# A change to a kernel

A Trainium2 kernel in Tile. Each change is traced through the code before it is run; then its result is given, and at the end why.

## The inputs

From the reference program:

~~~python
D_MODEL = 1024
BATCH = 1
SEQ = 512
DEPTH = 2
HG_HEADS = 4
HG_DK = 128
HG_DV = 128
HG_CHUNK = 64
HG_QK = HG_HEADS * HG_DK
HG_W = HG_HEADS * HG_DV
SG_GROUPS = 4
SG_CHUNK = 128
SG_W = 512
SG_GW = SG_W // SG_GROUPS
AT_QHEADS = 8
AT_KVHEADS = 2
AT_HD = 64
AT_WINDOW = 128
AT_BLOCK = 128
AT_W = AT_QHEADS * AT_HD
AT_KVW = AT_KVHEADS * AT_HD
ROPE_THETA = 10000.0
N_BRANCH = 3
EPS = 1e-6
N_IN = 3 * HG_QK + 2 * HG_W + 3 * SG_W + 2 * AT_W + 2 * AT_KVW + N_BRANCH * D_MODEL
kernel_name = 'hybrid_hgrn2_gmlp_swa_gated_block'
_drawn_inputs = setup_inputs
def setup_inputs(seed: int = 0) -> dict:
    key = jax.random.key(seed)
    ks = jax.random.split(key, 16)
    f32 = jnp.float32
    nrm = lambda k, shape, scale: jax.random.normal(k, shape, f32) * scale
    return {
        'x': jax.random.normal(ks[0], (BATCH, SEQ, D_MODEL), f32),
        'w_in': nrm(ks[1], (DEPTH, D_MODEL, N_IN), D_MODEL ** -0.5),
        'norm_gain': 1.0 + nrm(ks[2], (DEPTH, D_MODEL), 0.02),
        'lb_logits': nrm(ks[3], (DEPTH, 2 * HG_QK), 1.0),
        'hg_norm_gain': 1.0 + nrm(ks[4], (DEPTH, HG_HEADS, HG_DV), 0.02),
        'sg_ln_gain': 1.0 + nrm(ks[5], (DEPTH, SG_W), 0.02),
        'sg_ln_bias': nrm(ks[6], (DEPTH, SG_W), 0.02),
        'w_spatial': nrm(ks[7], (DEPTH, SG_GROUPS, SG_CHUNK, SG_CHUNK), SG_CHUNK ** -0.5),
        'b_spatial': 1.0 + nrm(ks[8], (DEPTH, SG_GROUPS, SG_CHUNK), 0.02),
        'q_norm_gain': 1.0 + nrm(ks[9], (DEPTH, AT_HD), 0.02),
        'k_norm_gain': 1.0 + nrm(ks[10], (DEPTH, AT_HD), 0.02),
        'sink_logits': nrm(ks[11], (DEPTH, AT_QHEADS), 0.5),
        'w_branch_a': nrm(ks[12], (DEPTH, HG_W, D_MODEL), HG_W ** -0.5),
        'w_branch_b': nrm(ks[13], (DEPTH, SG_W, D_MODEL), SG_W ** -0.5),
        'w_branch_c': nrm(ks[14], (DEPTH, AT_W, D_MODEL), AT_W ** -0.5),
        'w_out': nrm(ks[15], (DEPTH, D_MODEL, D_MODEL), D_MODEL ** -0.5),
    }
def setup_inputs(seed=0):
    import zlib
    import numpy as np
    out = dict(_drawn_inputs(seed))
    spreads = {}
    factors = {'hg_norm_gain': 6.476,
     'sg_ln_gain': 8.0,
     'sg_ln_bias': 8.0,
     'b_spatial': 8.0,
     'q_norm_gain': 8.0,
     'k_norm_gain': 8.0,
     'sink_logits': 8.0}
    for name, (base, spread) in spreads.items():
        noise = np.random.default_rng([zlib.crc32(name.encode()), seed]).standard_normal(out[name].shape)
        drawn = base * np.exp(spread * noise) if base else spread * noise
        out[name] = __import__('jax').numpy.asarray(drawn.astype(out[name].dtype))
    for name, factor in factors.items():
        out[name] = (out[name] * factor).astype(out[name].dtype)
    return out
~~~

## The kernel

This version passes the check below. Parts that the changes do not touch are left out, as marked.

~~~python
import numpy as np
import concourse.bass as bass
from concourse import mybir
from concourse.masks import make_identity
F32 = mybir.dt.float32
F32R = mybir.dt.float32r
I32 = mybir.dt.int32
AF = mybir.ActivationFunctionType
ALU = mybir.AluOpType
AX = mybir.AxisListType.X
PSUM = bass.MemoryType.PSUM
P = 128
D = 1024
T = 512
L = 2
NT = T // P
KT = D // P
H = 4
EPS = 1e-6
NEG, MASKED = -3.0e38, -1.0e30
GC1 = 0.044715
GC2 = 2.0 * 0.7978845608028654
C_QA, C_FF, C_FB, C_IA, C_ZA = 0, 512, 1024, 1536, 2048
C_UB, C_VB, C_ZB = 2560, 3072, 3584
C_QC, C_KV, C_ZC = 4096, 4608, 4864
C_GA, C_GB, C_GC = 5376, 6400, 7424
R_BS, R_GQ, R_GQS, R_GK, R_GKS, R_SINK, R_LEN = 0, 512, 576, 640, 704, 768, 776
V_LB, V_HG, V_LNG, V_LNB, V_LEN = 0, 16, 24, 32, 40
MERGE = [0, 4, 1, 5, 2, 6, 3, 7]
def weight_plan():
    plan = []
    def nat(c):
        for i in range(4):
            plan.append(("n", c, i))
    nat(C_QC)
    for g in range(2):
        plan.append(("z", g))
    for i in range(2):
        plan.append(("k", C_KV, i))
    for g in range(2, 4):
        plan.append(("z", g))
    nat(C_IA)
    for h in range(H):
        for c in (C_QA, C_FF, C_FB, C_ZA):
            plan.append(("t", c + P * h))
        if h == 1:
            nat(C_VB)
        if h % 2 == 1:
            for g in (h - 1, h):
                plan.append(("t", C_UB + P * g))
                plan.append(("t", C_ZB + P * g))
    for br, cg in ((2, C_GC), (1, C_GB), (0, C_GA)):
        for n, j in enumerate(MERGE):
            plan.append(("t", cg + P * j))
            if n % 2 == 0:
                plan.append(("b", br, j, MERGE[n + 1]))
    for r, u in ((0, 0), (0, 1), (1, 1), (1, 0)):
        for i in range(2):
            plan.append(("o", u, 2 * r + i))
    return plan
PLAN = weight_plan()
NW = len(PLAN)
def operand_plan():
    ops = []
    for l in range(L):
        ops += [(l * NW + k, ()) for k in range(NW - 8)]
        x, y, z, w = ([l * NW + NW - 8 + 2 * q + i for i in range(2)] for q in range(4))
        ops += [(x[i], ()) for i in range(2)]
        ops += [(x[i], ((x[i], y[i]),)) for i in range(2)]
        ops += [(x[i], ((x[i], z[i]), (y[i], z[i]))) for i in range(2)]
        ops += [(z[i], ()) for i in range(2)]
        ops += [(w[i], ()) for i in range(2)]
        ops += [(y[i], ()) for i in range(2)]
        ops += [(x[i], ((x[i], w[i]),)) for i in range(2)]
    return ops
OPERANDS = operand_plan()
def pack_weights(w_in, wa, wb, wc, wo):
    out = np.empty((L * NW, P, 1024), w_in.dtype)
    for l in range(L):
        wi = w_in[l].reshape(KT, P, -1)
        wcp = wc[l].reshape(2, 4, 64, D).transpose(1, 0, 2, 3)
        br = [w.reshape(4, P, D) for w in (wa[l], wb[l], wcp)]
        w2 = wo[l].reshape(KT, P, D)
        for i, it in enumerate(PLAN):
            if it[0] == "t":
                blk = wi[:, :, it[1] : it[1] + P]
            elif it[0] == "z":
                g = C_ZC + it[1] * 64
                blk = np.concatenate([wi[:, :, g : g + 64], wi[:, :, g + 256 : g + 320]], axis=2)
            elif it[0] == "k":
                blk = wi[4 * it[2] : 4 * it[2] + 4, :, it[1] : it[1] + 256]
            elif it[0] == "n":
                blk = wi[2 * it[2] : 2 * it[2] + 2, :, it[1] : it[1] + 512]
            elif it[0] == "b":
                w = br[it[1]]
                blk = np.concatenate([w[:, :, c * P : (c + 1) * P] for c in it[2:]], axis=0)
            else:
                blk = w2[2 * it[2] : 2 * it[2] + 2, :, it[1] * 512 : it[1] * 512 + 512]
            out[l * NW + i] = blk.transpose(1, 0, 2).reshape(P, 1024)
    return out
def custom(tile, off, dims):
    a = tile[:]
    return bass.AP(a.tensor, a.offset + off, [list(a.ap[0])] + [list(d) for d in dims])
def hybrid_kernel(tc, x, wpk, brow, gainb, pvec, wsp, trig, amask, imask, out):
    nc = tc.nc
    from contextlib import ExitStack
    with ExitStack() as es:
        cp = es.enter_context(tc.tile_pool(name="const", bufs=1))
        wp = es.enter_context(tc.tile_pool(name="wts", bufs=4))
        sb = es.enter_context(tc.tile_pool(name="work", bufs=2))
        pp = es.enter_context(tc.tile_pool(name="psum", bufs=3, space=PSUM))
        dp = es.enter_context(tc.tile_pool(name="spill", bufs=1, space=bass.MemoryType.DRAM))
        build(nc, tc, cp, wp, sb, pp, dp, x, wpk, brow, gainb, pvec, wsp, trig, amask, imask, out)
N_RAW, N_HI, N_LO = 4, 5, 4
LAG, QLAG = 8, 11
N_M4, N_T2, N_PM, N_PS = 19, 7, 3, 5
def build(nc, tc, cp, wp, sb, pp, dp, x, wpk, brow, gainb, pvec, wsp, trig, amask, imask, out):
    V, S, G, E = nc.vector, nc.scalar, nc.gpsimd, nc.tensor
    cnt = [0]
    def nm(s):
        cnt[0] += 1
        return f"{s}_{cnt[0]}"
    def m4(shape=(P, 1024), dt=F32):
        return sb.tile(list(shape), dt, name=nm("m4"), tag="m4", bufs=N_M4)
    def t2(shape=(P, 512), dt=F32):
        return sb.tile(list(shape), dt, name=nm("t2"), tag="t2", bufs=N_T2)
    def small(n):
        return sb.tile([P, n], F32, name=nm("sm"), tag="small", bufs=24)
    def ps_main(shape=(P, 512)):
        return pp.tile(list(shape), F32, name=nm("pm"), tag="pm", bufs=N_PM)
    def ps_side(shape=(P, 512), dt=F32):
        return pp.tile(list(shape), dt, name=nm("ps"), tag="ps", bufs=N_PS)
    pin = tc.keep_in_program_order
    def free(ins):
        pass
    wstate = {"loaded": 0, "conv": 0}
    raws, his, los = {}, {}, {}
    def w_load_to(i):
        while wstate["loaded"] < min(i, L * NW):
            k = wstate["loaded"]
            if k % NW in range(NW - 8, NW - 4):
                t = m4()
            else:
                t = wp.tile([P, 1024], F32, name=nm("wr"), tag="wr", bufs=N_RAW)
            pin(nc.sync.dma_start(t, wpk[k]))
            raws[k] = t
            wstate["loaded"] += 1
    def raw(k):
        w_load_to(k + 1)
        return raws[k]
    def w_conv_to(i, order=free, eng=V):
        while wstate["conv"] < min(i, len(OPERANDS)):
            n = wstate["conv"]
            k, add = OPERANDS[n]
            for a, b in add:
                G.tensor_tensor(raw(a), raw(a), raw(b), ALU.add)
            r = raw(k)
            hi = wp.tile([P, 1024], F32R, name=nm("wh"), tag="wh", bufs=N_HI)
            lo = wp.tile([P, 1024], F32R, name=nm("wl"), tag="wl", bufs=N_LO)
            split(r, hi, lo, order, eng)
            his[n], los[n] = hi, lo
            wstate["conv"] += 1
    def split(src, hi_dst, lo_dst, order=free, eng=V):
        order(S.copy(hi_dst, src))
        order(eng.tensor_tensor(lo_dst, src, hi_dst.bitcast(F32), ALU.subtract))
    wi = [0]
    def w_next():
        i = wi[0]
        wi[0] += 1
        w_conv_to(i + 1)
        return his[i], los[i]
    def w_ahead(n, eng=V):
        w_conv_to(wi[0] + n, eng=eng)
        w_load_to(OPERANDS[min(wi[0] + n, len(OPERANDS) - 1)][0] + N_RAW)
    def x_tile(src, tb):
        t = m4()
        pin(nc.sync.dma_start(t, src[tb * P : (tb + 1) * P, :]))
        return t
    def load_gain(l):
        t = m4()
        pin(nc.sync.dma_start(t, gainb[l].partition_broadcast(P)))
        return t
    xt = [x_tile(x, 0)]
    gain = load_gain(0)
    w_load_to(1)
    xt.append(x_tile(x, 1))
    w_load_to(N_RAW)
    xt += [x_tile(x, tb) for tb in range(2, NT)]
    x1 = dp.tile([T, D], F32, name="x1")
    touch = small(1)
    V.memset(touch, 0.0)
    S.activation(touch, touch, AF.Sigmoid)
    ident = cp.tile([P, P], F32, name="ident")
    make_identity(nc, ident)
    ones = cp.tile([P, P], F32, name="ones")
    V.memset(ones, 1.0)
    warm = ps_side()
    for _ in range(24):
        E.matmul(warm[:, :P], ident, ident, start=True, stop=True)
    def rstd(ss, n, scale, order=free, small=small):
        v, y, a = small(n), small(n), small(n)
        order(V.tensor_scalar(v, ss, -0.5 * scale, -0.5 * EPS, ALU.mult, ALU.add))
        magic = float(0x5F3759DF - 0x40400000)
        order(V.tensor_scalar(y.bitcast(I32), v.bitcast(I32), -0.5, magic, ALU.mult, ALU.add))
        for _ in range(3):
            order(V.tensor_tensor(a, y, y, ALU.mult))
            order(V.tensor_tensor(a, a, v, ALU.mult))
            order(V.scalar_tensor_tensor(y, a, 1.5, y, ALU.add, ALU.mult))
        return y
    def rope_row(l):
        rr = cp.tile([P, R_LEN - R_GQ], F32, name=nm("rr"), tag="rr", bufs=1)
        pin(nc.sync.dma_start(rr, brow[l, R_GQ:].partition_broadcast(P)))
        return rr
    def rope_tables(rr, order=free):
        tabs = cp.tile([P, 4, NT, 64], F32, name=nm("tabs"), tag="tabs", bufs=1)
        for i in range(2):
            pin(nc.sync.dma_start(tabs[:, 2 * i : 2 * i + 2], trig))
        order(G.tensor_scalar_mul(rr[:, :P], rr[:, :P], 0.125))
        for i in range(4):
            gb = rr[:, 64 * i : 64 * i + 64].unsqueeze(1).broadcast_to((P, NT, 64))
            order(G.tensor_tensor(tabs[:, i], tabs[:, i], gb, ALU.mult))
        return tabs
    def gate_consts(l, eng):
        br = cp.tile([P, R_GQ], F32, name=nm("br"), tag="br", bufs=1)
        eng.dma_start(br, brow[l, :R_GQ].partition_broadcast(P))
        ws = cp.tile([P, 4, P], F32, name=nm("ws"), tag="ws", bufs=1)
        eng.dma_start(ws, wsp[l])
        return br, ws
    class Prelude:
        def __init__(self, gain):
            self.gain = gain
            self.xs = {}
            self.r = {}
            self.hth = sb.tile([P, KT, T], F32R, name=nm("hth"), tag="hth", bufs=1)
            self.htl = sb.tile([P, KT, T], F32R, name=nm("htl"), tag="htl", bufs=1)
        def squares(self, tbs, c0, c1, order=free):
            ss = small(len(tbs))
            for i, tb in enumerate(tbs):
                if tb not in self.xs:
                    self.xs[tb] = m4()
                order(S.activation(self.xs[tb][:, c0:c1], xt[tb][:, c0:c1], AF.Square, accum_out=ss[:, i : i + 1]))
            return ss
        def stats(self, tbs, ss, order=free):
            r = rstd(ss, len(tbs), 1.0 / D, order)
            for i, tb in enumerate(tbs):
                self.r[tb] = r[:, i : i + 1]
        def scale(self, tbs, order=free, c=slice(0, D)):
            for tb in tbs:
                order(
                    V.scalar_tensor_tensor(
                        self.xs[tb][:, c], xt[tb][:, c], self.r[tb], self.gain[:, c], ALU.mult, ALU.mult
                    )
                )
        def turn(self, tb, order=free, halves=range(2)):
            for half in halves:
                pt = ps_side((P, 4, P))
                for k in range(4):
                    kk = half * 4 + k
                    E.transpose(pt[:, k, :], self.xs[tb][:, kk * P : (kk + 1) * P], ident)
                ks, ts = slice(4 * half, 4 * half + 4), slice(tb * P, (tb + 1) * P)
                split(pt, self.hth[:, ks, ts], self.htl[:, ks, ts], order)
    pre = Prelude(gain)
    LO, HI = slice(0, 512), slice(512, D)
    pre.stats([0], pre.squares([0], 0, D, pin), pin)
    w_conv_to(1, pin, G)
    pre.scale([0], pin, LO)
    pre.scale([0], pin, HI)
    pre.turn(0, pin, [0])
    pre.turn(0, pin, [1])
    w_conv_to(2, pin, G)
    pre.stats([1], pre.squares([1], 0, D, pin), pin)
    pre.scale([1], pin, LO)
    pre.scale([1], pin, HI)
    pre.turn(1, pin)
    w_conv_to(3, pin)
    w_conv_to(4, pin, G)
    pre.stats([2, 3], pre.squares([2, 3], 0, D, pin), pin)
    rr = rope_row(0)
    am = cp.tile([P, 3 * P], F32, name="am")
    nc.sync.dma_start(am, amask)
    im = cp.tile([P, 5, 32], I32, name="im")
    nc.sync.dma_start(im, imask)
    pvc = cp.tile([P, V_LEN], F32, name="pvc")
    nc.sync.dma_start(pvc, pvec)
    lb = cp.tile([P, L, 8], F32, name="lb")
    oml = cp.tile([P, L, 8], F32, name="oml")
    def lower_bounds():
# ... lines 288 to 290 left out
        ex = cp.tile([P, L, 8], F32, name="ex")
# ... lines 292 to 306 left out
    IN_ORDER = [(kt, j) for kt in range(8) for j in range(3)]
    LATE_LOW = [
# ... lines 309 to 313 left out
    def nat_part(po, units, hth, htl, tb, passes, first, last):
        for n, (kt, j) in enumerate(passes):
            wh, wl = units[kt // 2]
            o = (kt % 2) * 512
            a = (htl if j == 1 else hth)(kt, tb)
            b = wl if j == 2 else wh
            E.matmul(
                po, a, b[:, o : o + 512], start=first and n == 0, stop=last and n == len(passes) - 1
            )
    def nat_block(units, hth, htl, tb, mid=None, passes=IN_ORDER):
        po = ps_main()
        nat_part(po, units, hth, htl, tb, passes[:12], True, False)
        if mid is not None:
            mid()
        nat_part(po, units, hth, htl, tb, passes[12:], False, True)
        return po
    def nat_two(units, hth, htl, tbs, between):
        po = [ps_main() for _ in tbs]
        for n, (i, u) in enumerate(((0, 0), (0, 1), (1, 0), (1, 1), (0, 2), (1, 2), (0, 3), (1, 3))):
            passes = [(2 * u + k, j) for j in range(3) for k in range(2)]
            nat_part(po[i], units, hth, htl, tbs[i], passes, u == 0, u == 3)
            if n < 7:
                between(n)
        return po
    def nat_pair(units, hth, htl, pair, mid=None):
        po = ps_main((P, 2, 256))
        for k in range(2):
            if k == 1 and mid is not None:
                mid()
            tb = 2 * pair + k
            for n, (kt, j) in enumerate(IN_ORDER):
                wh, wl = units[kt // 4]
                o = (kt % 4) * 256
                a = (htl if j == 1 else hth)(kt, tb)
                b = wl if j == 2 else wh
                E.matmul(po[:, k, :], a, b[:, o : o + 256], start=n == 0, stop=n == 23)
        return po
    def t_block(wh, wl, o, mvh, mvl, nk, mid=None):
        po = ps_main()
        n = 0
        for kt in range(nk):
            if kt == nk // 2 and mid is not None:
                mid()
            a = wh[:, o + kt * P : o + (kt + 1) * P]
            b = wl[:, o + kt * P : o + (kt + 1) * P]
            for s, m in ((a, mvh(kt)), (a, mvl(kt)), (b, mvh(kt))):
                E.matmul(po, s, m, start=n == 0, stop=n == 3 * nk - 1)
                n += 1
        return po
    sides = []
    timed = []
    credit = [0.0]
    turn = [0]
    WIDTH = 2
    def step(waiting):
        act = [g for g in sides[:WIDTH] if g not in waiting]
        if not act:
            return None
        turn[0] += 1
        g = act[turn[0] % len(act)]
        try:
            c = next(g)
        except StopIteration:
            sides.remove(g)
            return 0.0
        if c is None:
            waiting.append(g)
            return 0.0
        return c
    def run_timed():
        for g in list(timed):
            c = 0.0
            while c is not None:
                credit[0] -= c
                c = next(g, "end")
                if c == "end":
                    timed.remove(g)
                    c = None
    def advance(us):
        credit[0] += us
        waiting = []
        run_timed()
        while sides and credit[0] > 0:
            c = step(waiting)
            if c is None:
                break
            credit[0] -= c
        credit[0] = min(credit[0], 2.0 * us if sides else 0.0)
    def together(gens):
        gens = list(gens)
        while gens:
            cost = 0.0
            for g in list(gens):
                c = 0.0
                while c is not None:
                    cost += c
                    c = next(g, "end")
# ... lines 411 to 415 left out
    def flush(upto=()):
        while (sides or timed) and (not upto or any(u in sides + timed for u in upto)):
            run_timed()
            step([])
        credit[0] = min(credit[0], 0.0)
    tabs = []
    for l in range(L):
        more = l + 1 < L
        hth, htl = pre.hth, pre.htl
        hg = pvc[:, V_HG + 4 * l : V_HG + 4 * l + 4]
        lng = pvc[:, V_LNG + 4 * l : V_LNG + 4 * l + 4]
        lnb = pvc[:, V_LNB + 4 * l : V_LNB + 4 * l + 4]
        def hnat(t):
            return lambda kt, tb: t[:, kt, tb * P : (tb + 1) * P]
        def htok(t):
            return lambda kt: t[:, kt, :]
        hN = (hnat(hth), hnat(htl))
        hT = (htok(hth), htok(htl))
        def yget(ts):
            return lambda kt: ts[kt // 2][:, kt % 2, :]
        def ytiles():
            return [m4((P, 2, T), F32R) for _ in range(2)], [m4((P, 2, T), F32R) for _ in range(2)]
        def ysplit(y):
            yh, yl = ytiles()
            for i in range(2):
                split(y[i], yh[i], yl[i])
            return yh, yl
        def nat_units(handler, us, before=None, two=False, passes=IN_ORDER):
            un = [w_next() for _ in range(4)]
            for tb in range(NT):
                if before is not None:
                    before(tb)
                if two and tb < 2:
# ... lines 449 to 453 left out
                    continue
                po = nat_block(un, *hN, tb, lambda: advance(us), passes if tb == 0 else IN_ORDER)
                if tb == NT - 1:
                    w_ahead(2)
                handler(tb, po)
                advance(us)
        def nat_kv(handler, us):
            un = (w_next(), w_next())
            for pair in range(2):
                po = nat_pair(un, *hN, pair, lambda: advance(us))
                if pair == 1:
                    w_ahead(1)
                handler(pair, po)
                advance(us)
        def main_t():
            po = t_block(*w_next(), 0, *hT, KT, lambda: advance(2.6))
            w_ahead(1)
            return po
        qt, rq = [None] * NT, []
        done = set()
        ktt = []
        vC = t2((P, NT, P))
        def rows(n):
            return sb.tile([P, n], F32, name=nm("rows"), tag="rows", bufs=5)
        def rotate(src, nh, it, tbs, order=free):
            nb = len(tbs)
            w = nb * nh * 64
            s4 = src.rearrange("p b (h d) -> p b h d", d=64)
            sq, a, b = t2(), t2(), t2()
            S.activation(sq[:, :w].rearrange("p (b n) -> p b n", b=nb), src, AF.Square)
            a4 = a[:, :w].rearrange("p (b h d) -> p b h d", b=nb, d=64)
            b4 = b[:, :w].rearrange("p (b h d) -> p b h d", b=nb, d=64)
            tC = tabs[0][:, it, tbs[0] : tbs[0] + nb, :].unsqueeze(2).broadcast_to((P, nb, nh, 64))
            tS = tabs[0][:, it + 1, tbs[0] : tbs[0] + nb, :].unsqueeze(2).broadcast_to((P, nb, nh, 64))
            order(V.tensor_tensor(a4, s4, tC, ALU.mult))
            order(V.tensor_tensor(b4[:, :, :, 0:32], s4[:, :, :, 32:64], tS[:, :, :, 0:32], ALU.mult))
            order(V.tensor_tensor(b4[:, :, :, 32:64], s4[:, :, :, 0:32], tS[:, :, :, 32:64], ALU.mult))
            V.tensor_tensor(a[:, :w], a[:, :w], b[:, :w], ALU.add)
            return a[:, :w].rearrange("p (h d) -> p h d", d=64), sq[:, :w].rearrange("p (h d) -> p h d", d=64)
        def turn32(src, dst):
            n = src.shape[1]
            x = t2((P, 2, n, 32))
            V.transpose(x.rearrange("p c n j -> p n c j"), src.rearrange("p n (c j) -> p n c j", j=32))
            xd = dp.tile([P, 2, 32 * n], F32, name=nm("xd"))
            G.dma_start(xd, x.rearrange("p c n j -> p c (n j)"))
            for half in range(2):
                G.dma_start(dst[64 * half : 64 * half + 64], xd.rearrange("(a i) c n -> (i c) a n", i=32))
        def rope_q(tb, po):
            if tb == 0:
                rq.append(rows(8 * NT))
            q8, sq = rotate(po.unsqueeze(1), 8, 0, [tb], pin)
            yield 3.0
            for _ in range(3):
                yield None
            V.tensor_reduce(rq[0][:, 8 * tb : 8 * tb + 8], sq, AX, ALU.add)
            qr = m4((P, 4, 256))
            turn32(q8, qr)
            yield 1.5
# ... lines 512 to 515 left out
            for _ in range(QLAG):
                yield None
            qt[tb] = m4((P, 8, P), F32R)
            qv = qr.rearrange("p a (h j) -> p h a j", j=32)
            qo = qt[tb].rearrange("p h (a j) -> p h a j", j=32)
# ... lines 521 to 526 left out
        def rope_k(pair, po):
            vt = t2((P, 2, P))
            pin(S.copy(vt, po[:, :, 128:256]))
            vd = dp.tile([P, 2, P], F32, name=nm("vd"))
            G.dma_start(vd, vt)
            for k in range(2):
                G.dma_start(vC[:, 2 * pair + k, :], vd[:, k, :].rearrange("(b j) d -> j b d", j=32))
            ss = small(4)
            k4, sq = rotate(po[:, :, 0:128], 2, 2, [2 * pair, 2 * pair + 1])
            V.tensor_reduce(ss, sq, AX, ALU.add)
            r = rstd(ss, 4, 1.0 / 64)
            yield 1.5
            yield None
            V.tensor_tensor(k4, k4, r.unsqueeze(2).broadcast_to((P, 4, 64)), ALU.mult)
            kr = t2((P, 4, P))
            turn32(k4, kr)
            yield 1.0
            for _ in range(QLAG):
                yield None
            if not ktt:
                ktt.extend((m4((P, 2, T), F32R), m4((P, 2, T), F32R)))
            for k in range(2):
                kv = kr[:, :, 64 * k : 64 * k + 64].rearrange("p a (g j) -> p g a j", j=32)
# ... lines 550 to 557 left out
        def begin(g):
            next(g)
            timed.append(g)
        def do_q(tb, po):
            begin(rope_q(tb, po))
        def do_kv(pair, po):
            begin(rope_k(pair, po))
        def attention(qb):
            k0, k1 = max(qb - 1, 0), min(qb + 2, NT)
            while not (("q", qb) in done and ("k", (k1 - 1) // 2) in done):
                yield None
            nkb = k1 - k0
# ... lines 570 to 572 left out
            sm = sb.tile([P, 3, 8, P], F32, name=nm("scores"), tag="scores", bufs=1)
            amv = am[:, off : off + nk].rearrange("p (k t) -> p k t", t=P)
            for h in range(8):
                g = h // 4
                sp = ps_side()
                E.matmul(sp[:, :nk], qt[qb][:, h, :], ktt[0][:, g, k0 * P : k1 * P], start=True, stop=False)
                E.matmul(sp[:, :nk], qt[qb][:, h, :], ktt[1][:, g, k0 * P : k1 * P], start=False, stop=True)
# ... lines 580 to 589 left out
            for h in range(8):
                p = sm[:, :nkb, h, :]
                S.activation(p, p, AF.Exp, bias=m[:, h : h + 1], accum_out=dn[:, h : h + 1])
                if h == 3:
                    yield 0.0
# ... lines 595 to 606 left out
            for kb in range(nkb):
# ... lines 608 to 611 left out
                pd = dp.tile([P, 4, 256], F32, name=nm("pd"))
# ... lines 613 to 619 left out
        def values(qb, k0, pts):
            for _ in range(LAG):
                yield None
            po = ps_side((P, 4, 4, 32))
            for kb, pt in enumerate(pts):
                for g in range(2):
                    E.matmul(
# ... lines 627 to 629 left out
                        start=kb == 0,
                        stop=kb == len(pts) - 1,
                        tile_position=(0, 64 * g),
                    )
# ... lines 634 to 640 left out
        def all_attention():
            for qb in range(NT):
                yield from attention(qb)
        def rest_of_prelude(tb):
            if l == 0 and tb == 0:
                pre.scale([2, 3], pin)
                tabs.append(rope_tables(rr, pin))
            if tb >= 2:
                pre.turn(tb)
        sink = rr[:, R_SINK - R_GQ : R_SINK - R_GQ + 8]
        nat_units(do_q, 2.6, rest_of_prelude, l == 0, LATE_LOW)
        szc = [m4((P, 2, T)) for _ in range(2)]
        for g in range(4):
            if g == 2:
# ... lines 655 to 663 left out
            advance(2.6)
        vA = [m4((P, 2, 512)) for _ in range(2)]
        def do_ia(tb, po):
            S.copy(vA[tb // 2][:, tb % 2, :], po)
        nat_units(do_ia, 2.6)
        yA = [m4((P, 2, T)) for _ in range(2)]
        br, ws = gate_consts(l, nc.sync)
        def gates(po, d, h, ff, kd):
            f, k = ff[:, 1 - d, :], kd[:, d, :]
            S.activation(f, po, AF.Sigmoid)
            S.activation(k, po, AF.Sigmoid, scale=-1.0)
            c = 4 * d + h
            o, b = oml[:, l, c : c + 1], lb[:, l, c : c + 1]
            V.tensor_scalar(f, f, o, b, ALU.mult, ALU.add)
            V.tensor_scalar_mul(k, k, o)
        def gla(h, q, ff, kd, z):
            ksum = t2()
            V.tensor_tensor(ksum, kd[:, 0, :], kd[:, 1, :], ALU.add)
            qd = m4((P, 2, T))
            V.tensor_tensor(qd, ff, q.unsqueeze(1).broadcast_to((P, 2, T)), ALU.mult)
            cb = ps_side((P, 4, 4, 32))
            pc = sb.tile([P, 4, 32], F32, name=nm("pc"), tag="pc", bufs=2)
            pm = m4((P, 4, 256))
            def q_op(t0, m):
                if m < 32:
                    return custom(qd, t0, ([2 * m, 16 // m], [T + m, 2], [1, m]))
                return qd[:, (t0 // m) & 1, t0 : t0 + min(m, P)]
            def k_mix(m):
                kx = t2()
                S.copy(
                    kx.rearrange("p (g b m) -> p g b m", b=2, m=m), custom(kd, 0, ([2 * m, nb // 2], [T + m, 2], [1, m]))
                )
                return kx
            def k_op(t0, m):
                return kd[:, (t0 // m) & 1, t0 : t0 + min(m, P)]
            def compact(slot, kk, qq):
                for j in range(16):
                    p0 = 32 * (j % 4)
                    E.matmul(
                        cb[p0 : p0 + 32, slot, j // 4, :], kk(32 * j), qq(32 * j),
                        start=True, stop=True, tile_position=(0, p0),
                    )
            def diag_dst(off, n):
                return custom(pm, off, ([512, 2], [384, 2], [1, n]))
# ... lines 708 to 713 left out
            while m < 256:
                if m <= 8:
                    slot = (lvl + 1) % 4
                    compact(slot, lambda t: kx[:, t : t + 32], lambda t: q_op(t, m))
                    V.copy_predicated(pc, im[:, lvl, :].unsqueeze(1).broadcast_to((P, 4, 32)), cb[:, slot])
                elif m <= 32:
                    if m == 16:
                        dg = ps_side((P, 4, P))
                    for j in range(16):
                        jq = j if m == 16 else j ^ 1
                        p0, f0 = 32 * (j % 4), 32 * (jq % 4)
                        E.matmul(
                            dg[p0 : p0 + 32, j // 4, f0 : f0 + 32],
                            kx[:, 32 * j : 32 * j + 32] if m == 16 else k_op(32 * j, m),
                            q_op(32 * jq, m),
                            start=True, stop=True, tile_position=(0, p0),
                        )
                elif m == 64:
                    for j in range(8):
                        p0, f0 = 64 * (j % 2), 64 * ((j ^ 1) % 2)
# ... lines 734 to 738 left out
                    for qu in range(4):
# ... lines 740 to 744 left out
                        )
                else:
                    l128 = ps_side((P, 4, P))
                    for c in range(4):
                        E.matmul(l128[:, c, :], k_op(P * c, m), q_op(P * (c ^ 1), m), start=True, stop=True)
# ... lines 750 to 757 left out
                if m < 128:
                    ffn = sb.tile([P, 2, ng], F32, name=nm("f2"), tag=f"f2_{h % 2}_{lvl % 2}", bufs=1)
# ... lines 760 to 767 left out
                yield None
            kt = ps_side((P, 4, P))
            for c in range(4):
                E.transpose(kt[:, c, :], k_op(P * c, m), ident)
            kts = t2((P, 4, P))
            S.copy(kts, kt)
            yield None
            st = ps_side((P, 2, P))
            for hf in range(2):
                for c in range(2):
                    E.matmul(
                        st[:, hf, :], kts[:, 2 * hf + c, :], vA[hf][:, c, h * P : (h + 1) * P], start=c == 0, stop=c == 1
                    )
            sts = t2((P, 2, P))
            S.copy(sts, st)
            yield None
            po = ps_side((P, 4, P))
            for t in range(4):
                hf = t // 2
# ... lines 787 to 794 left out
                E.matmul(po[:, t, :], q_op(P * t, m), sts[:, 1 - hf, :], start=False, stop=True)
            y = t2((P, 4, P))
            S.activation(y, po, AF.Square)
            ss = small(4)
            V.tensor_reduce(ss, y, AX, ALU.add)
            r = rstd(ss, 4, 1.0 / P)
            yield 0.7
            yield None
# ... lines 803 to 805 left out
            yield None
            pt = ps_side()
            for t in range(4):
                E.transpose(pt[:, t * P : (t + 1) * P], y[:, t, :], ident)
# ... lines 810 to 812 left out
        def gelu(po, tmp):
            S.activation(tmp, po, AF.Square)
            V.tensor_scalar(tmp, tmp, GC1, 1.0, ALU.mult, ALU.add)
            V.tensor_tensor(tmp, po, tmp, ALU.mult)
            S.activation(tmp, tmp, AF.Sigmoid, scale=GC2)
            V.tensor_tensor(tmp, po, tmp, ALU.mult)
        def do_vb(tb, po):
            if tb % 2 == 0:
                vg.append(m4((P, 2, 512)))
            gelu(po, vg[tb // 2][:, tb % 2, :])
        def ln_v():
# ... lines 824 to 829 left out
            r = rstd(mv2[:, :, 1], NT, 1.0)
            po = ps_side((P, 4, P))
            E.matmul(po, ones, ws, start=True, stop=True)
            for g in range(4):
# ... lines 834 to 841 left out
        def spatial(g):
            po = ps_side((P, 4, P))
            for n in range(NT):
                E.matmul(po[:, n, :], vg[n // 2][:, n % 2, g * P : (g + 1) * P], ws[:, g, :], start=True, stop=True)
            y = t2((P, 4, P))
            bs = br[:, R_BS + g * P : R_BS + (g + 1) * P].unsqueeze(1).broadcast_to((P, 4, P))
            V.scalar_tensor_tensor(y, po, lng[:, g : g + 1], bs, ALU.mult, ALU.add)
            u = uz[g // 2][:, g % 2, :]
            V.tensor_tensor(u, u, y.rearrange("p n t -> p (n t)"), ALU.mult)
            yield 2.0
        def do_uz(g):
            if g % 2 == 0:
                uz.append(m4((P, 2, T)))
            po = main_t()
            u = uz[g // 2][:, g % 2, :]
            gelu(po, u)
            advance(2.6)
            po = main_t()
            z = t2()
            S.activation(z, po, AF.Sigmoid)
            V.tensor_tensor(z, po, z, ALU.mult)
# ... lines 863 to 866 left out
        for h in range(H):
            po = main_t()
            q = t2()
            S.copy(q, po)
            advance(2.6)
            ff, kd = m4((P, 2, T)), m4((P, 2, T))
            for d in range(2):
                po = main_t()
# ... lines 875 to 884 left out
            if h == 1:
                nat_units(do_vb, 2.6)
                sides.insert(1, lnv)
                if more:
                    rr = rope_row(l + 1)
                    tabs[0] = rope_tables(rr)
# ... lines 891 to 893 left out
            if h == 3:
                sides[1:1] = spat
        acc, mgh, mgl, sums = [], [], [], []
        def merge(yh, yl, fn):
            pend = None
            for n, j in enumerate(MERGE):
                po = main_t()
                if len(acc) <= j % 4:
                    acc.append(m4((P, 2, T)))
                a = acc[j % 4][:, j // 4, :]
                sg = a if fn is acc_c else t2()
                S.activation(sg, po, AF.Sigmoid)
                if n % 2 == 0:
# ... lines 907 to 912 left out
        def acc_c(j, po, sg, a):
            V.tensor_tensor(a, po, a, ALU.mult)
        def acc_b(j, po, sg, a):
            V.tensor_tensor(sg, po, sg, ALU.mult)
            V.tensor_tensor(a, a, sg, ALU.add)
        def acc_a(j, po, sg, a):
# ... lines 919 to 922 left out
            f = acc[p]
            mgh.append(m4((P, 2, T), F32R))
            mgl.append(m4((P, 2, T), F32R))
            split(f, mgh[p], mgl[p])
            first, second = f[:, :, 0:256], f[:, :, 256:512]
            t = m4((P, 4, 256))
            V.tensor_tensor(t[:, 0], second[:, 0], second[:, 1], ALU.subtract)
            V.tensor_tensor(t[:, 1], t[:, 0], first[:, 0], ALU.subtract)
            V.tensor_tensor(t[:, 2], first[:, 0], second[:, 0], ALU.subtract)
            V.tensor_tensor(t[:, 3], first[:, 1], t[:, 1], ALU.add)
            sums.append(t)
        flush([att])
        flush(tails)
        merge(*ysplit(szc), acc_c)
        flush(spat)
        merge(*ysplit(uz), acc_b)
        flush()
        merge(*ysplit(yA), acc_a)
        sh = sb.tile([P, 4, 4, 256], F32R, name=nm("sh"), tag="hth", bufs=1)
        sl = sb.tile([P, 4, 4, 256], F32R, name=nm("sl"), tag="htl", bufs=1)
        for p in range(4):
            split(sums[p], sh[:, p], sl[:, p])
        xt = [x_tile(x if l == 0 else x1, tb) for tb in range(NT)]
        S1, S2, S3, S4 = range(4)
        def quarter(slot, half):
            return lambda ts, kt, g: ts[kt][:, slot, 256 * half + g * P : 256 * half + (g + 1) * P]
        def summed(n):
            return lambda t, kt, g: t[:, kt, n, g * P : (g + 1) * P]
        def product(get, mh, ml, handler, between=None, ahead=2):
            un = [w_next() for _ in range(2)]
            for g in range(2):
                if between is not None:
                    between(g)
                po = ps_main()
                for kt in range(4):
                    wh, wl = un[kt // 2]
                    o = (kt % 2) * 512
                    for n, (a, b) in enumerate(((mh, wh), (ml, wh), (mh, wl))):
                        E.matmul(
                            po, get(a, kt, g), b[:, o : o + 512], start=kt == 0 and n == 0, stop=kt == 3 and n == 2
                        )
                if g == 1 and ahead:
                    w_ahead(ahead)
                handler(g, po)
        part, common = {}, {}
        def add(second, u, g, term, op=ALU.add):
            xv = xt[2 * second + g][:, u * 512 : (u + 1) * 512]
            pin(V.tensor_tensor(xv, xv, term, op))
        def ready(second, u, g):
            tb, cs = 2 * second + g, slice(u * 512, (u + 1) * 512)
            if not more:
                S.dma_start(out[tb * P : (tb + 1) * P, cs], xt[tb][:, cs])
                return
            ss = pre.squares([tb], u * 512, (u + 1) * 512)
            if tb not in part:
                part[tb] = ss
                return
            S.dma_start(x1[tb * P : (tb + 1) * P, :], xt[tb])
            if g == 0:
                part["sum"] = small(2)
            pin(V.tensor_tensor(part["sum"][:, g : g + 1], ss, part[tb], ALU.add))
            if g == 1:
                pre.stats([tb - 1, tb], part["sum"], pin)
        def p1(g, po):
            add(0, 0, g, po)
            common[g] = t2()
            S.copy(common[g], po)
        def p2(g, po):
            add(0, 0, g, po)
            ready(0, 0, g)
        def p3(g, po):
            add(0, 1, g, po)
            ready(0, 1, g)
        def p4(g, po):
            add(1, 0, g, po)
            ready(1, 0, g)
        def p5(g, po):
            add(1, 1, g, po)
            add(0, 1, g, po)
        def p6(g, po):
            pin(V.tensor_tensor(common[g], common[g], po, ALU.add))
            add(0, 1, g, common[g], ALU.subtract)
        def p7(g, po):
            pin(V.tensor_tensor(common[g], common[g], po, ALU.add))
            add(1, 1, g, common[g], ALU.subtract)
            add(1, 0, g, common[g])
            ready(1, 1, g)
        def next_layer(g):
            if more:
                if g == 0:
                    pre.scale([0, 1], pin)
                pre.turn(g)
        product(quarter(0, 0), mgh, mgl, p1)
        product(summed(S1), sh, sl, p5)
        product(summed(S2), sh, sl, p6)
        if more:
            pre = Prelude(load_gain(l + 1))
        product(summed(S4), sh, sl, p3)
        product(quarter(1, 0), mgh, mgl, p2)
        product(summed(S3), sh, sl, p7)
        product(quarter(1, 1), mgh, mgl, p4, next_layer, 2 if more else 0)
        if more:
            pre.scale([2, 3], pin)
def host_arrays(inputs):
    a = {k: np.asarray(v) for k, v in inputs.items()}
    ct = np.ascontiguousarray
    f = a["x"].dtype
    arrays = {}
    arrays["x"] = ct(a["x"].reshape(T, D))
    arrays["wpk"] = pack_weights(a["w_in"], a["w_branch_a"], a["w_branch_b"], a["w_branch_c"], a["w_out"])
    def swap(g):
        return np.concatenate([g[:, 32:], g[:, :32]], axis=1)
    qg, kg = a["q_norm_gain"], a["k_norm_gain"]
    arrays["brow"] = ct(
        np.concatenate(
            [
                a["b_spatial"].reshape(L, 512),
                qg,
                swap(qg),
                kg,
                swap(kg),
                a["sink_logits"],
            ],
            axis=1,
        )
    )
    arrays["gainb"] = ct(a["norm_gain"])
    lbl = a["lb_logits"].reshape(L, 8, P).transpose(2, 0, 1).reshape(P, 16)
    hgt = a["hg_norm_gain"].transpose(2, 0, 1).reshape(P, 8)
    lnt = [a[n].reshape(L, 4, P).transpose(2, 0, 1).reshape(P, 8) for n in ("sg_ln_gain", "sg_ln_bias")]
    arrays["pvec"] = ct(np.concatenate([lbl, hgt] + lnt, axis=1))
    arrays["wsp"] = ct(a["w_spatial"].transpose(0, 3, 1, 2))
    half = 32
    inv = (10000.0 ** (-np.arange(half, dtype=np.float64) / half)).astype(np.float32)
    ang = np.arange(T, dtype=np.float32)[:, None] * inv[None, :]
    c = np.cos(ang.astype(np.float64)).astype(np.float32)
    s = np.sin(ang.astype(np.float64)).astype(np.float32)
    cc = np.concatenate([c, c], axis=1).reshape(NT, P, 64).transpose(1, 0, 2)
    sn = np.concatenate([-s, s], axis=1).reshape(NT, P, 64).transpose(1, 0, 2)
    arrays["trig"] = ct(np.stack([cc, sn], axis=1))
    qi, ki = np.arange(P)[:, None], np.arange(P)[None, :]
    arrays["amask"] = ct(
        np.concatenate(
            [np.where(ki >= qi, 0.0, MASKED), np.zeros((P, P)), np.where(ki <= qi, 0.0, MASKED)], axis=1
        ).astype(np.float32)
    )
    si, ti = (np.arange(P) % 32)[:, None], np.arange(32)[None, :]
    xr = si ^ ti
    masks = [(xr >= m) & (xr < 2 * m) for m in (1, 2, 4, 8)] + [xr < 16]
    arrays["imask"] = ct(np.stack(masks, axis=1).astype(np.int32))
    assert arrays["x"].dtype == f
    return arrays
NAMES = ["x", "wpk", "brow", "gainb", "pvec", "wsp", "trig", "amask", "imask"]
def kernel(**inputs):
# ... lines 1077 to 1081 left out
    args = [
        nc.dram_tensor(f"in_{n}", arrays[n].shape, mybir.dt.from_np(arrays[n].dtype), kind="ExternalInput").ap()
        for n in NAMES
    ]
    out = nc.dram_tensor("out_0_dram", (T, D), F32, kind="ExternalOutput").ap()
# ... lines 1087 to 1091 left out
~~~

## The check

Each version is built for the chip and then run in the instruction-level simulator with its race detector on. The run must end, and the outputs must be finite and agree with the reference within bounds. A version can fail by a data race, a semaphore race, a deadlock, NaN or inf, wrong values, a read of memory that it has not written, or a refusal by the build. The simulator fills memory that was never written with NaN and refuses most reads of bytes that still belong to an earlier tile. Tile gives a tile its slot at its first write; tiles of one tag take their slots in the order in which the code first writes them, while other ready work may be reordered; a deadlock over slots is found when the kernel is built.

## Change 1, to the kernel above

~~~diff
--- before.py
+++ after.py
@@ -54,22 +54,23 @@
             plan.append(("t", cg + P * j))
             if n % 2 == 0:
                 plan.append(("b", br, j, MERGE[n + 1]))
-    for r, u in ((0, 0), (0, 1), (1, 1), (1, 0)):
+    for r, u in ((0, 0), (1, 0), (0, 1), (1, 1)):
         for i in range(2):
             plan.append(("o", u, 2 * r + i))
     return plan
 PLAN = weight_plan()
 NW = len(PLAN)
+HELD = [NW - 8, NW - 7, NW - 4, NW - 3]
 def operand_plan():
     ops = []
     for l in range(L):
         ops += [(l * NW + k, ()) for k in range(NW - 8)]
-        x, y, z, w = ([l * NW + NW - 8 + 2 * q + i for i in range(2)] for q in range(4))
+        x, w, y, z = ([l * NW + NW - 8 + 2 * q + i for i in range(2)] for q in range(4))
         ops += [(x[i], ()) for i in range(2)]
+        ops += [(w[i], ()) for i in range(2)]
         ops += [(x[i], ((x[i], y[i]),)) for i in range(2)]
         ops += [(x[i], ((x[i], z[i]), (y[i], z[i]))) for i in range(2)]
         ops += [(z[i], ()) for i in range(2)]
-        ops += [(w[i], ()) for i in range(2)]
         ops += [(y[i], ()) for i in range(2)]
         ops += [(x[i], ((x[i], w[i]),)) for i in range(2)]
     return ops
@@ -138,7 +139,7 @@
     def w_load_to(i):
         while wstate["loaded"] < min(i, L * NW):
             k = wstate["loaded"]
-            if k % NW in range(NW - 8, NW - 4):
+            if k % NW in HELD:
                 t = m4()
             else:
                 t = wp.tile([P, 1024], F32, name=nm("wr"), tag="wr", bufs=N_RAW)
@@ -1013,12 +1014,12 @@
                     pre.scale([0, 1], pin)
                 pre.turn(g)
         product(quarter(0, 0), mgh, mgl, p1)
+        product(quarter(1, 0), mgh, mgl, p2)
         product(summed(S1), sh, sl, p5)
         product(summed(S2), sh, sl, p6)
         if more:
             pre = Prelude(load_gain(l + 1))
         product(summed(S4), sh, sl, p3)
-        product(quarter(1, 0), mgh, mgl, p2)
         product(summed(S3), sh, sl, p7)
         product(quarter(1, 1), mgh, mgl, p4, next_layer, 2 if more else 0)
         if more:
~~~

### Trace

1. Hunks in order.
   - The output-weight plan goes from x, y, z, w to x, w, y, z, where x=(0,0), w=(1,0), y=(0,1), z=(1,1). It alters the order of `wpk` blocks.
   - `HELD` names offsets NW-8, NW-7, NW-4, NW-3.
   - `operand_plan` unpacks x, w, y, z and converts w second.
   - `w_load_to` puts HELD blocks in tag "m4" (19 slots) and the others in "wr" (4 slots).
   - The p2 product moves to second place, ahead of `pre = Prelude(load_gain(l + 1))`.

2. Do names and blocks still agree? With B=NW-8: x=B,B+1; w=B+2,B+3; y=B+4,B+5; z=B+6,B+7. `pack_weights` builds from PLAN, so the contents follow. HELD covers x and y, as before. Names and bytes agree.

3. Does each product get its operand? The ops are x, w, x+y, x+y+z (with y+=z), z, y+z, x+y+z+w, two each, 14 in all. The calls are p1, p2, p5 (S1), p6 (S2), p3 (S4), p7 (S3), p4. In the old order p2 took plain w, and w is never an add's destination, so the pairing is unchanged. `OPERANDS` length is unchanged.

4. Do the sums survive? p2 adds its term to xt[g] columns 0:512. After p1 and p2 nothing else adds to (0,0), so `ready(0, 0, g)` sees a final value. p5, p6, p3 finish (0,1) before `ready(0, 1, g)`. The values hold.

5. Can "wr" lock? Its tail order is w0, w1, z0, z1, then the next layer's n0, n1. In the S1 product wi=6, so `w_ahead(2)` loads up to OPERANDS[8]=B+6 plus 4, which is n0 and n1. n0 needs w0's slot, read last by the add of op 12, traced in the S3 product. The DMA is pinned, so `load_gain(l + 1)` queues behind it. Op 12's add needs x0's op 6 readers, whose hi and lo slots come free through products 1 to S1. The gain is first read by `pre.scale([0, 1], pin)`, traced after op 12. None of that chain needs the gain or n0, so this is delay, not a cycle.

6. Which `pre` does p2 use at l=0? `ready` runs `ss = pre.squares([tb], u * 512, (u + 1) * 512)` when `more` is true. At p2, `pre` is still layer 0's object, because the new one is made after p6. In it, `if tb not in self.xs` is false for tb 0 and 1: `xs` holds the m4 tiles made by `pre.squares([0], ...)` and `([1], ...)` at kernel start. So the Square activation writes old xs[0] and xs[1]. At l=1 `ready` returns before this.

7. Does that spoil numbers? The useful result is `accum_out=ss`, a fresh small tile stored in `part[tb]`. p3 then uses the new `pre`, and `pre.stats` stores r there. `scale` later rewrites all 1024 columns of the new xs. The values are right if the schedule exists.

8. What does the late write do to slots? A tile's release waits for all its accessors. Old xs[0] and xs[1] were last read by `turn(0)` and `turn(1)` near the start; now their last accessor is at the end of layer 0. Two of 19 m4 slots stay occupied through the whole layer, leaving 17.

9. Are 17 enough? In the head loop around h=3, live m4 tiles are szc 2, vA 2, yA 2, vg 2, uz 2, making 10. A running `gla` holds ff, kd, qd, pm: 14. The next head's ff and kd: 16. Attention is only forced out by `flush([att])` after the loop, so ktt 2 and at least one qt can remain: 19. The two old xs tiles give 21. Earlier heads can also overlap. Exact interleaving depends on left-out parts of attention, do_uz and the head loop, so this total is an estimate.

10. Can it resolve by waiting? The old tiles are released only after p2's activation, which needs p2's product, the merges, yA and every head. A head's m4 tile that finds no slot waits on those, and they wait on it. If slots were taken strictly in rotation, the 19th tile after xs[0] would already wait on it. The cycle closes at build time.

11. Tail count: mgh and mgl 8, xt 4, x and y 4, old xs 2 make 18 at p2. After that the old pair frees, and gain plus new xs reach 19. The tail itself fits.

12. Weighing: mapping, algebra and "wr" hold. The fault is the move of p2 ahead of the new Prelude, pinning two early m4 tiles across layer 0. The forecast is a slot deadlock found when the kernel is built; the remaining doubt is whether the middle has two spare slots.

Verdict before the run: it deadlocks (chance of passing: 10 in 100).

### Result

The version deadlocked.

~~~text
DeadlockException: Deadlock detected!
Tile br_944_5699 (needed by I-5700, InstDMACopy from kernel.py::226) is waiting for a slot of tag 'br' of pool 'const' (bufs=1); all of that tag's slots are held by br_181_988.
Tile ws_945_5701 (needed by I-5702, InstDMACopy from kernel.py::228) is waiting for a slot of tag 'ws' of pool 'const' (bufs=1); all of that tag's slots are held by ws_182_990.
Tile f2_298_1751 (needed by I-1752, InstTensorTensor from kernel.py::761) is waiting for a slot of tag 'f2_0_0' of pool 'work' (bufs=1); all of that tag's slots are held by f2_281_1549.
Tile scores_244_1335 (needed by I-1339, InstCustomDveAnt from kernel.py::581) is waiting for a slot of tag 'scores' of pool 'work' (bufs=1); all of that tag's slots are held by scores_208_1144.
Tile ps_253_1378 (needed by I-1379, InstMatmult from kernel.py::579) is waiting for a slot of tag 'ps' of pool 'psum' (bufs=5); all of that tag's slots are held by ps_245_1336, ps_246_1340, ps_247_1344, ps_248_1348, ps_252_1374.
Tile m4_236_1312 (needed by I-1313, InstStreamTranspose from kernel.py::610) is waiting for a slot of tag 'm4' of pool 'work' (bufs=19); all of that tag's slots are held by m4_144_812, m4_145_815, m4_146_816, m4_155_881, m4_157_910, m4_158_911, m4_15_126, m4_179_986, m4_189_1049, m4_190_1050, m4_195_1094, m4_198_1112, m4_226_1265, m4_228_1270, m4_229_1271, m4_231_1285, m4_26_167, m4_82_444, m4_83_445.
Tile t2_282_1551 (needed by I-1552, InstTensorCopy from kernel.py::694) is waiting for a slot of tag 't2' of pool 'work' (bufs=7); all of that tag's slots are held by t2_188_1040, t2_225_1263, t2_261_1444, t2_266_1451, t2_267_1453, t2_272_1460, t2_43_236.
Tile f2_300_1774 (needed by I-1775, InstTensorTensor from kernel.py::761) is waiting for a slot of tag 'f2_1_0' of pool 'work' (bufs=1); all of that tag's slots are held by f2_283_1589.
[cut]
~~~

## Trying a fix

Steps 6, 8 and 10 found it: layer 0's old prelude tiles stay live to p2. The message agrees: m4_15_126 and m4_26_167, the earliest-numbered holders among the 19 of tag 'm4', are likely old xs[0] and xs[1], while m4_236_1312 waits. The message is cut. Making the new Prelude before the p2 product supplies the missing owner.

~~~diff
--- before.py
+++ after.py
@@ -1015,9 +1015,9 @@
                 pre.turn(g)
         product(quarter(0, 0), mgh, mgl, p1)
+        if more:
+            pre = Prelude(load_gain(l + 1))
         product(quarter(1, 0), mgh, mgl, p2)
         product(summed(S1), sh, sl, p5)
         product(summed(S2), sh, sl, p6)
-        if more:
-            pre = Prelude(load_gain(l + 1))
         product(summed(S4), sh, sl, p3)
         product(summed(S3), sh, sl, p7)
~~~

Old xs tiles end with the early turns again, so the heads regain both slots. The new risk is the m4 tail: mgh and mgl 8, xt 4, x and y 4, gain 1, new xs 2, exactly 19. The y tiles are released before xs[2] and xs[3] are needed. The gain load now precedes n0, whose 'wr' slot waits for op 12; that wait should touch only the sync queue. A pass is likely. Chance of passing: 86 in 100.

The patched version passed the check.

The run confirms in the simulator, not on a chip, that the patch cures the fault, with p2 still second. It gives up slack in "m4": the gain and the first new `xs` tiles take slots from p2 on. Whether the tail peaks at exactly 19 was not shown. The forecast's "'wr' slot waits for op 12" is false: z0's slot frees at op 8's split, and n0 can take it.

## Why change 1 failed

Tile releases a tile only after all its accessors, so a write through a Prelude's cached `xs` extends that tile's life, whatever the written values are used for. The rule comes from the code together with Tile's release rule. Before the change, both `ready` calls that start tb 0 and 1 came after `pre = Prelude(load_gain(l + 1))`, and the early tiles ended with their turns. Counting the calls of `nm` from the start of `build` makes old xs[0] `m4_15` and old xs[1] `m4_26`, and both are among the holders in the message.

On a chip. The build stops while the instructions are being ordered, so no program exists and nothing reaches a chip.

The trace in hindsight. Steps 6 and 8 decided it, and they hold.

Step 5 is false at "n0 needs w0's slot": slots come from a free pool, and z0's is last read by the split of op 8, so it can serve earlier. The conclusion of no cycle stands.

Step 9 is false, likely, in placing the jam "around h=3" with vg and uz among 21. The highest m4 holder is m4_231, the waiting tile is m4_236, and m4_189 and m4_190 fit head 0's ff and kd. The shown jam is 19 held plus one waiting, early in the head loop. That step rested on left-out lines of attention and `do_uz` and said so. The result settles step 12's doubt: the middle did not have two spare slots.

Step 11's tail was not reached in the failing version. The patched version passed with the gain and new xs tiles made earlier, in place of the old pair.

To carry over. When a call is moved ahead of the rebinding of an object that caches tiles, check which object it now writes through. One late write to an old tile holds its slot across everything between, so recount that tag there.
